# A change to a kernel

A Trainium2 kernel in raw Bass. Each change is traced through the code before it is run; then its result is given, and at the end why.

## The inputs

From the reference program:

~~~python
D_MODEL = 1024
BATCH = 1
SEQ = 512
DEPTH = 1
N_MIXERS = 2
N_ATTN_LAYERS = (DEPTH + N_MIXERS - 1) // N_MIXERS
N_FOURIER_LAYERS = DEPTH // N_MIXERS
N_DIFF_HEADS = 8
DIFF_HEAD_DIM = D_MODEL // N_DIFF_HEADS // 2
DIFF_V_DIM = 2 * DIFF_HEAD_DIM
Q_BLOCK = 128
N_FOURIER_GROUPS = 4
FOURIER_GROUP_DIM = D_MODEL // N_FOURIER_GROUPS
N_EXPERT_GROUPS = 4
EXPERTS_PER_GROUP = 4
N_EXPERTS = N_EXPERT_GROUPS * EXPERTS_PER_GROUP
EXPERT_TOP_K = 2
D_EXPERT = D_MODEL // 2
N_ADA = 6
ADA_INIT_SCALE = 0.5
EPS = 1e-6
CHUNK = 64
FOX_HEADS = 8
FOX_HEAD_DIM = 64
FOX_WIDTH = FOX_HEADS * FOX_HEAD_DIM
RWKV_HEADS = 8
RWKV_HEAD_DIM = 64
RWKV_WIDTH = RWKV_HEADS * RWKV_HEAD_DIM
W_LORA = 64
A_LORA = 64
G_LORA = 128
GN_EPS = 64e-5
PEER_HEADS = 8
PEER_N_KEYS = 128
PEER_N_EXPERTS = PEER_N_KEYS * PEER_N_KEYS
PEER_HALF = 128
PEER_TOPK = 16
PEER_TOKEN_BLOCK = 128
DN_ALPHA = (2 * DEPTH) ** 0.25
DN_BETA = (8 * DEPTH) ** -0.25
LN_EPS = 1e-5
_drawn_inputs = setup_inputs
def setup_inputs(seed=0):
    out = dict(first_inputs(seed))
    for name, value in second_inputs(seed + 1).items():
        if name != "x":
            out[name + "_2"] = value
    return out
def setup_inputs(seed=0):
    import zlib
    import numpy as np
    out = dict(_drawn_inputs(seed))
    spreads = {}
    factors = {'norm_mix': 5.221,
     'norm_ffn': 4.347,
     'attn_lam_q1': 3.978,
     'attn_lam_k1': 5.337,
     'attn_lam_q2': 7.913,
     'attn_lam_k2': 8.0,
     'attn_subln': 5.272,
     'router_group_b': 8.0,
     'router_expert_b': 8.0,
     'fox_f_bias_2': 37.088,
     'rwkv_w2_2': 8.0,
     'rwkv_k_k_2': 42.693,
     'rwkv_k_a_2': 4.1,
     'rwkv_ln_g_2': 4.932,
     'rwkv_ln_b_2': 33.058,
     'ln1_b_2': 4.093,
     'ln2_b_2': 5.685}
    for name, (base, spread) in spreads.items():
        noise = np.random.default_rng([zlib.crc32(name.encode()), seed]).standard_normal(out[name].shape)
        drawn = base * np.exp(spread * noise) if base else spread * noise
        out[name] = __import__('jax').numpy.asarray(drawn.astype(out[name].dtype))
    for name, factor in factors.items():
        out[name] = (out[name] * factor).astype(out[name].dtype)
    return out
~~~

## The kernel

This version passes the check below. Parts that the changes do not touch are left out, as marked.

~~~python
import math
from contextlib import ExitStack, contextmanager
import numpy as np
import concourse.bass as bass
from concourse import mybir
F32 = mybir.dt.float32
F32R = mybir.dt.float32r
I32 = mybir.dt.int32
U32 = mybir.dt.uint32
ALU = mybir.AluOpType
ACT = mybir.ActivationFunctionType
AX = mybir.AxisListType
P = 128
D = 1024
T = 512
KT = D // P
TT = T // P
HEADS = 8
DH = 64
EXPERTS = 16
# ... lines 21 to 28 left out
KEYS = 128
TOPK = 16
OVERFLOW = 7
BLOCKS = EXPERTS + OVERFLOW
# ... lines 33 to 48 left out
        self.eng, self.sem, self.base, self.k, self.reg, self.per = eng, sem, 0, 0, None, 0
# ... lines 50 to 73 left out
RAW = 3
AHEAD = 3
CH = 1024
class Stream:
    def __init__(self, m, segments):
# ... lines 79 to 83 left out
        self.total = n
# ... lines 85 to 97 left out
    def weights(self, pe, name, k, it=0):
        pe.wait_ge(self.m.split_done, self.count(name, k, it, more=1))
        slot = (self.start[name] + k) % AHEAD
        return self.m.w_high[:, slot, :], self.m.w_low[:, slot, :]
    def high(self, act, name, k, it=0):
        n = self.start[name] + k + AHEAD
        if n >= self.total:
            return
        act.wait_ge(self.m.slot_full[n % RAW], self.full(name, k + AHEAD, it))
        self.m.nc.scalar.copy(self.m.w_high[:, n % AHEAD, :], self.m.raw[:, n % RAW, :]
                              ).then_inc(self.m.high_done, 1)
    def low(self, dve, name, k, it=0):
        n = self.start[name] + k + AHEAD
        if n >= self.total:
            return
        dve.wait_ge(self.m.high_done, self.count(name, k, it, more=AHEAD + 1))
        self.m.nc.vector.tensor_tensor(self.m.w_low[:, n % AHEAD, :], self.m.raw[:, n % RAW, :],
                                       self.m.w_high[:, n % AHEAD, :].bitcast(F32), ALU.subtract
                                       ).then_inc(self.m.split_done, 1)
    def load(self, sp, name, k, it=0, first=False):
        rounds, period, parts = self.segments[name]
        slot = (self.start[name] + k) % RAW
        if not first:
            settle(self.m, sp, self.m.split_done, self.count(name, k, it, more=1 - RAW))
        dst, src = parts(self.m.raw[:, slot, :], k, it)
        sp.dma_start(dst, src).then_inc(self.m.slot_full[slot], 16)
    def load_after(self, sp, name, k):
        n = self.start[name] + k + RAW + AHEAD
# ... lines 126 to 128 left out
    def loads(self, sp, *names):
        rounds, period, _ = self.segments[names[-1]]
        lo = self.start[names[0]] + RAW + AHEAD
        hi = min(self.start[names[-1]] + rounds * period + RAW + AHEAD, self.total)
# ... lines 133 to 145 left out
def columns(w, period):
    kt = w.shape[0] // P
    width = CH // kt
    src = w.rearrange("(k p) f -> p k f", p=P)
    def parts(slot, k, it):
        return slot.rearrange("p (k f) -> p k f", k=kt), src[:, :, bass.ds(it * (period * width) + k * width, width)]
    return parts
def wide_columns(w, period):
    src = w.rearrange("(k p) f -> p k f", p=P)
    def parts(slot, k, it):
        return (slot.rearrange("p (k f) -> p k f", f=256),
                src[:, (k % 2) * 4:(k % 2) * 4 + 4, bass.ds(it * (period * P) + (k // 2) * 256, 256)])
    return parts
class Wide:
    RAW, READY, PARTS = 6, 3, 6
    def __init__(self, m, sb):
        self.m = m
        self.raw = sb("wide_raw", [P, self.RAW, 2 * CH])
        self.high_of = sb("wide_high", [P, self.READY, 2 * CH], F32R)
        self.low_of = sb("wide_low", [P, self.READY, 2 * CH], F32R)
# ... lines 166 to 169 left out
    def load(self, sp, n):
        if n >= self.RAW:
            sp.wait_ge(self.lows, n - self.RAW + 1)
        at, part = wide_row(n)
        sp.dma_start(self.raw[:, n % self.RAW, :], self.m.i["w_experts"][ORDER[at] * self.PARTS + part]
                     ).then_inc(self.full[n % self.RAW], 16)
    def load_past(self, pool, n, at):
        pool.wait_ge(self.lows, n - self.RAW + 1)
        o = (ORDER[wide_row(n)[0]] - EXPERTS) * self.PARTS + wide_row(n)[1]
        self.m.nc.gpsimd.indirect_dma_start(
            out=self.raw[:, n % self.RAW, :], out_offset=None, in_=self.m.i["w_experts"].rearrange("n p f -> (n p) f"),
# ... lines 181 to 184 left out
        before = [k for k in range(n % self.RAW, n, self.RAW) if (k in self.past) == (n in self.past)]
        act.wait_ge(sems[n % self.RAW], 16 * (len(before) + 1))
    def high(self, act, n):
# ... lines 188 to 192 left out
        self.m.nc.scalar.copy(self.high_of[:, n % self.READY, :], self.raw[:, n % self.RAW, :]).then_inc(self.highs, 1)
    def low(self, dve, n):
# ... lines 195 to 197 left out
        self.m.nc.vector.tensor_tensor(self.low_of[:, n % self.READY, :], self.raw[:, n % self.RAW, :],
# ... lines 199 to 228 left out
class Ada:
    SLOTS, CHUNKS = 3, 4
    def __init__(self, m, sb):
        self.m = m
        self.raw = sb("ada_raw", [P, self.SLOTS, 2 * D])
        self.cond = sb("ada_cond", [P, D])
        self.full = [m.sem(f"ada_full{n}") for n in range(self.SLOTS)]
        self.used, self.added = m.sem("ada_used"), m.sem("ada_added")
    def load(self, sp, n):
        if n >= self.SLOTS:
            sp.wait_ge(self.used, 2 * (n - self.SLOTS + 1))
        sp.dma_start(self.raw[:, n % self.SLOTS, :], self.m.i["ada_w"][n]).then_inc(self.full[n % self.SLOTS], 16)
    def dots(self, dve, v, c):
        n = ADA_ORDER.index(v) * self.CHUNKS + c
        dve.wait_ge(self.full[n % self.SLOTS], 16 * (n // self.SLOTS + 1))
        for j in range(2):
            rows, at = self.raw[:, n % self.SLOTS, j * D:(j + 1) * D], v * KT + 2 * c + j
            self.m.nc.vector.scalar_tensor_tensor(out=rows, in0=rows, scalar=1.0, in1=self.cond[:], op0=ALU.mult,
                                                  op1=ALU.mult, accum_out=self.m.mod[:, at:at + 1]).then_inc(self.used, 1)
# ... lines 248 to 253 left out
def pack_ada(w):
    return w.T.reshape(6, 4, 2, P, D)[list(ADA_ORDER)].reshape(24, 2, P, D).transpose(0, 2, 1, 3).reshape(24, P, 2 * D)
def opening(nc, m, high, low):
# ... lines 257 to 261 left out
    with nc.Block() as block, ExitStack() as mem:
        sb = lambda n, s: mem.enter_context(nc.sbuf_tensor("op_" + n, s, F32))
# ... lines 264 to 267 left out
        def _(sp):
# ... lines 269 to 271 left out
            sp.dma_start(m.ada.cond[:], m.i["c"].broadcast_to([P, D])).then_inc(c_loaded, 16)
# ... lines 273 to 281 left out
            for n in range(RAW):
                m.stream.load(sp, "attn_qk", n, first=True)
        @block.gpsimd
        def _(pool):
# ... lines 286 to 290 left out
            link(nc.gpsimd.memset(m.halves[:], 0.0))
            link(nc.gpsimd.memset(m.halves[0:DH, 0:DH], 1.0))
            link(nc.gpsimd.memset(m.halves[DH:P, DH:P], 1.0))
# ... lines 294 to 303 left out
        def _(act):
# ... lines 305 to 317 left out
            for n in range(AHEAD):
                m.stream.high(act, "attn_qk", n - AHEAD)
        @block.vector
        def _(dve):
            link = Chain(dve, chain_s)
            dve.wait_ge(cond_made, 1)
            for c in range(Ada.CHUNKS):
                m.ada.dots(dve, 1, c)
            dve.wait_ge(summed, 1)
            nc.vector.tensor_scalar(inv_rms[:], m.ps[:, 0, :], 1.0 / D, EPS, ALU.mult, ALU.add).then_inc(eased, 1)
# ... lines 328 to 335 left out
            for c in range(Ada.CHUNKS):
                m.ada.dots(dve, 0, c)
# ... lines 338 to 350 left out
            for n in range(AHEAD):
                m.stream.low(dve, "attn_qk", n - AHEAD)
def rms_norm(nc, m, name, scale, shift, high, low, keep=False, full=None):
    squared, summed, rooted, chain_s, scaled, highs = (m.sem(f"{name}_{n}") for n in (
        "squared", "summed", "rooted", "chain", "scaled", "highs"))
    with nc.Block() as block, ExitStack() as mem:
# ... lines 357 to 375 left out
        def _(dve):
# ... lines 377 to 381 left out
            link(nc.vector.tensor_scalar(inv_rms[:], m.ps[:, 0, :], 1.0 / D, EPS, ALU.mult, ALU.add))
# ... lines 383 to 395 left out
def inverse_rms(nc, m, name, out):
    squared, summed, averaged, rooted = (m.sem(f"{name}_{n}") for n in ("squared", "summed", "averaged", "rooted"))
    with nc.Block() as block, nc.sbuf_tensor(f"{name}_sq", [P, KT, T], F32) as sq:
# ... lines 399 to 411 left out
        def _(dve):
            dve.wait_ge(summed, 1)
            nc.vector.tensor_scalar(out, m.ps[:, 0, :], 1.0 / D, EPS, ALU.mult, ALU.add).then_inc(averaged, 1)
# ... lines 415 to 443 left out
def qkv_projection(nc, m, high, low, qT, kT, v):
    bank_free, chain_s = m.sem("qkv_bank_free"), m.sem("qkv_chain")
    router_loaded = m.sem("qkv_router_loaded")
    with nc.Block() as block:
        @block.sync
        def _(sp):
            for n in range(RAW, RAW + AHEAD):
# ... lines 451 to 480 left out
        def _(dve):
            link = Chain(dve, chain_s)
            for n in range(16 + 8):
                m.stream.done(dve, "attn_qk", n)
                m.stream.low(dve, "attn_qk", n)
                if n < 16:
                    m.ada.dots(dve, 2 + n // 4, n % 4)
# ... lines 488 to 491 left out
def diff_attention(nc, m, qT, kT, v, xbuf):
# ... lines 493 to 497 left out
    with nc.Block() as block, ExitStack() as mem:
        sb = lambda n, s, dt=F32: mem.enter_context(nc.sbuf_tensor("da_" + n, s, dt))
# ... lines 500 to 509 left out
        empty = sb("empty", [P, D])
# ... lines 511 to 555 left out
        def _(act):
# ... lines 557 to 560 left out
            def exponentials(u):
                for c in range(2):
                    act.wait_ge(biased, 2 * u + c + 1)
                    nc.scalar.activation(e[:, u % 2, c, :], s[:, u % 2, c, :], ACT.Exp, scale=-1.0,
                                         bias=neg_max[:, u % 2, c:c + 1], accum_out=z[:, u % 2, c:c + 1]).then_inc(exped, 1)
# ... lines 566 to 591 left out
        def _(dve):
# ... lines 593 to 595 left out
            def biased_scores(u):
# ... lines 597 to 601 left out
                for c in range(2):
                    dve.wait_ge(scored, 2 * u + c + 1)
                    nc.vector.tensor_tensor_reduce(out=s[:, u % 2, c, :], in0=m.ps[:, 4 * (u % 2) + c, :],
                                                   in1=bias[:, h % 2, at:at + T], scale=-1.0, scalar=-NEG, op0=ALU.add,
                                                   op1=ALU.min, accum_out=neg_max[:, u % 2, c:c + 1]).then_inc(biased, 1)
# ... lines 607 to 626 left out
        sb = lambda n, s: mem.enter_context(nc.sbuf_tensor("hn_" + n, s, F32))
# ... lines 628 to 705 left out
        sb = lambda n, s, dt=F32: mem.enter_context(nc.sbuf_tensor("ro_" + n, s, dt))
# ... lines 707 to 713 left out
        before = sb("before", [P, P])
        at_i, at_f = sb("at_i", [P, 2, EXPERTS], I32), sb("at_f", [P, 2, EXPERTS])
        which_i, which = sb("which_i", [P, OVERFLOW], I32), sb("which", [P, OVERFLOW])
# ... lines 717 to 856 left out
def experts(nc, m, wide, chosen, xbuf, ybuf):
# ... lines 858 to 864 left out
    with nc.Block() as block, ExitStack() as mem:
        sb = lambda n, s, dt=F32: mem.enter_context(nc.sbuf_tensor("ex_" + n, s, dt))
        xs = sb("xs", [P, XS, D])
# ... lines 868 to 870 left out
        y = sb("y", [P, 2, D])
        @block.sync
        def _(sp):
# ... lines 874 to 882 left out
            total = BLOCKS * wide.PARTS
            for b in range(XS):
                load(b)
            for n in range(wide.RAW, total + BEHIND):
                if n < total and n not in wide.past:
# ... lines 888 to 900 left out
        def _(pe):
# ... lines 902 to 928 left out
            def project_out(b, part):
# ... lines 930 to 935 left out
                for j in range(2):
                    f = 2 * (part - 4) + j
                    for half in range(2):
                        last = times(nc, m.ps[:, Y + half, :], [hh[:, f, :], hl[:, f, :]],
                                     [v[:, j * D + half * T:j * D + (half + 1) * T] for v in w],
# ... lines 941 to 964 left out
        def _(act):
# ... lines 966 to 971 left out
            def gate(b):
# ... lines 973 to 990 left out
            gate(0)
# ... lines 992 to 995 left out
            for b in range(1, BLOCKS):
# ... lines 997 to 999 left out
                gate(b)
# ... lines 1001 to 1053 left out
def combine(nc, m, pos, gains, ybuf):
    scaled, summed, turned, added = (m.sem("co_" + n) for n in ("scaled", "summed", "turned", "added"))
    fetched = [m.keep_sem(f"co_fetched{tt}") for tt in range(TT)]
    with nc.Block() as block, ExitStack() as mem:
        sb = lambda n, s: mem.enter_context(nc.sbuf_tensor("co_" + n, s, F32))
        ys, part = sb("ys", [P, TT, 2, D]), sb("part", [P, TT, D])
# ... lines 1060 to 1091 left out
def second_projection(nc, m, gain, high, low, fq, fk, fv, cols, negc, cq):
    bank_free, f_done, f_steps, f_chain, c_ready, c_turned, spread, spread_read, c_read = (m.sem("sp_" + n) for n in (
        "bank_free", "f_done", "f_steps", "f_chain", "c_ready", "c_turned", "spread", "spread_read", "c_read"))
    f_loaded = m.sem("sp_f_loaded")
    scaled, highs, lows = (m.sem("sp_" + n) for n in ("scaled", "highs", "lows"))
    with nc.Block() as block, ExitStack() as mem:
        sb = lambda n, s: mem.enter_context(nc.sbuf_tensor("sp_" + n, s, F32))
# ... lines 1099 to 1220 left out
def fox_attention(nc, m, fq, fk, fv, negc, cq, yf, high, low, sgbuf):
# ... lines 1222 to 1225 left out
    with nc.Block() as block, ExitStack() as mem:
        sb = lambda n, s: mem.enter_context(nc.sbuf_tensor("fa_" + n, s, F32))
# ... lines 1228 to 1282 left out
        def _(act):
# ... lines 1284 to 1292 left out
            def exponential(u):
                h, qt, b, n, rows = unit(u)
                act.wait_ge(maxed, u + 1)
                nc.scalar.activation(e[:, b, 0:n], s[:, b, 0:n], ACT.Exp, bias=neg_max[:, b:b + 1], accum_out=z[:, b:b + 1]
# ... lines 1297 to 1341 left out
def make_masks(nc, m, pool, done, masks):
    link = Chain(pool, done)
    def triangle(out, strict, upper):
        link(nc.gpsimd.tensor_copy(out, m.halves[:]))
# ... lines 1346 to 1348 left out
    for at, strict in ((0, True), (1, False), (2, True), (3, False)):
# ... lines 1350 to 1370 left out
def time_mix_inputs(nc, m, cols, w, masks, high, low, sgbuf):
# ... lines 1372 to 1375 left out
    with nc.Block() as block, ExitStack() as mem:
        sb = lambda n, s: mem.enter_context(nc.sbuf_tensor("ti_" + n, s, F32))
# ... lines 1378 to 1396 left out
        def _(pe):
# ... lines 1398 to 1419 left out
            for f in range(F):
                last = nc.tensor.matmul(m.ps[:, f, :], m.halves[:], t1[:, f, :], start=True, stop=True)
# ... lines 1422 to 1425 left out
            for f in range(F):
                last = nc.tensor.matmul(m.ps[:, f, :], m.halves[:], t1[:, f, :], start=True, stop=True)
# ... lines 1428 to 1541 left out
def recurrence(nc, m, w, masks, yr):
# ... lines 1543 to 1551 left out
    with nc.Block() as block, ExitStack() as mem:
        sb = lambda n, s, dt=F32: mem.enter_context(nc.sbuf_tensor("rc_" + n, s, dt))
# ... lines 1554 to 1561 left out
        S = sb("S", [P, 3, F, DH])
# ... lines 1563 to 1575 left out
        def _(pe):
            def turn(it):
# ... lines 1578 to 1581 left out
                for n, src in enumerate((w.b, w.k, w.v)):
                    for f in range(F):
                        last = nc.tensor.transpose(m.ps[:, TURN_AT[n], f * P:(f + 1) * P], src[:, f, tokens(it)], m.ident[:])
# ... lines 1585 to 1702 left out
        def _(act):
# ... lines 1704 to 1708 left out
            def token_majors(it):
                if it >= 2:
                    act.wait_ge(yo_done, it - 1)
                for n, dst in enumerate((Bt, Ct, Vt)):
                    act.wait_ge(turned, it * 3 + n + 1)
                    nc.scalar.copy(dst[:, it % 2, :], m.ps[:, TURN_AT[n], :]).then_inc(tm_read, 1)
# ... lines 1715 to 1835 left out
def merge_to_norm(nc, m, w, yf, yr, yf_parts, yr_parts, cols, spare, t, sgbuf, merged):
    names = ("summed", "centred", "squared", "spread", "eased", "logged", "rooted", "scaled", "shifted", "timed", "yf_high",
             "yf_low", "yr_high", "yr_low", "gated", "paired", "added", "m_high", "m_low", "x_made", "x_summed", "mean_made",
             "x_centred", "x_squared", "x_eased", "x_rooted")
    (summed, centred, squared, spread, eased, logged, rooted, scaled, shifted, timed, yf_high, yf_low, yr_high, yr_low,
# ... lines 1841 to 1846 stand in the diff
    with nc.Block() as block:
        @block.sync
        def _(sp):
            for n in range(4):
                if n < 3:
                    sp.dma_start(cols[:, 4 * n:4 * n + 4, 1:T + 1], sgbuf[4 * n:4 * n + 4].rearrange("n p t -> p n t")
                                 ).then_inc(sg_loaded[n], 16)
                    continue
# ... lines 1855 to 1860 stand in the diff
                if k == 0:
                    pe.wait_ge(yf_low, 4)
                v = [x.rearrange("p (k f) -> p k f", k=4) for x in m.stream.weights(pe, "merge", k)]
# ... lines 1864 to 1883 left out
            for f in range(F):
                nc.tensor.matmul(m.ps[:, f, :], m.halves[:], yr[:, f, :], start=True, stop=True).then_inc(summed, 1)
            fox(0)
            for f in range(F):
                pe.wait_ge(squared, f + 1)
                nc.tensor.matmul(m.ps[:, f, :], m.halves[:], t[:, f, :], start=True, stop=True).then_inc(spread, 1)
# ... lines 1890 to 1948 left out
        def _(dve):
# ... lines 1950 to 2009 left out
            nc.vector.tensor_scalar(mean, m.ps[:, MEAN, :], 1.0 / D, None, ALU.mult).then_inc(mean_made, 1)
# ... lines 2011 to 2014 left out
            nc.vector.tensor_scalar(rstd, m.ps[:, SPREAD, :], 1.0 / D, LN_EPS, ALU.mult, ALU.add).then_inc(x_eased, 1)
DENSE = (0, 1)
SPARSE = (2, 3)
DT = len(DENSE) * P
# ... lines 2019 to 2034 stand in the diff
        for k in range(len(some) - 1):
            one(k, *some[k])
        link(one(len(some) - 1, *some[-1]))
    val, idx, rest, top = table.val, table.idx, table.rest, table.scores
    every(lambda k, tt, a: nc.vector.max(val[:, tt, a, 0:8], top[:, tt, a, :]))
    every(lambda k, tt, a: nc.vector.match_replace(rest[:, k, :], val[:, tt, a, 0:8], top[:, tt, a, :], NEG))
# ... lines 2041 to 2052 stand in the diff
        self.keys = piece(row(32), 2 * HEADS * KEYS).rearrange("p (h k) -> p h k", k=KEYS)
        self.q = piece(row(40), 4 * DT).rearrange("p (n t) -> p n t", t=DT)
        self.scores = piece(row(96), TT * 2 * HEADS * KEYS).rearrange("p (t h k) -> p t h k", t=TT, k=KEYS)
        self.ln2 = piece(0, 2 * D).rearrange("p (n d) -> p n d", d=D)
        self.y = piece(row(8), len(DENSE) * D).rearrange("p (n d) -> p n d", d=D)
        at = [row(WORK_AT)]
# ... lines 2059 to 2073 left out
        self.eq = work(HEADS * K * K).rearrange("p (h a k) -> p h a k", h=HEADS, k=K)
        self.gsum = work(HEADS).rearrange("p (h o) -> p h o", o=1)
        self.i, self.j, self.g = (work(TT * HEADS * K).rearrange("p (t h k) -> p t h k", t=TT, k=K) for _ in range(3))
        more = place("tb_ring", [P, TABLES - RAW, CH], F32, offset=m.w_at)
# ... lines 2078 to 2094 stand in the diff
            sp.wait_ge(self.used, k - TABLES + 1)
        elif k < RAW:
            sp.wait_ge(self.q_used, max(n + 1 for n in range(QUERIES) if n % RAW == k))
        src = self.m.i["u"][k] if k < KEYS else self.m.i["v"][k - KEYS]
        sp.dma_start(self.ring[k % TABLES], src).then_inc(self.full[k % TABLES], 16)
    def rows(self, pe, k):
        pe.wait_ge(self.full[k % TABLES], 16 * (k // TABLES + 1))
        return self.ring[k % TABLES]
class Sparse:
# ... lines 2104 to 2115 stand in the diff
            m.sem("sp_" + x) for x in ("flat_made", "consumed", "activated", "weighted", "started", "spare_free"))
    def slot(self, g):
        return g % GATHERS if g < DOTS else (g - DOTS) % LATE_GATHERS
    def rows(self, g):
        return (self.ring + self.late)[self.slot(g)]
    def which(self, g):
        return divmod(g, SLOTS_EACH) if g < DOTS else ((g - DOTS) % len(SPARSE), (g - DOTS) // len(SPARSE))
    def turn(self, g):
        return len([k for k in range(g) if self.slot(k) == self.slot(g)])
    def gather(self, pool, g):
        before = [k for k in range(g) if self.slot(k) == self.slot(g)]
        tile, s = self.which(g)
        if before:
            pool.wait_ge(self.consumed, before[-1] + 1)
        if g in FLAT_AT:
            pool.wait_ge(self.flat_made, FLAT_AT.index(g) + 1)
        if g == DOTS + GATHERS:
            pool.wait_ge(self.spare_free, 1)
        src = self.m.i["u_rows"] if g < DOTS else self.m.i["v"].rearrange("i j d -> (i j) d")
        self.m.nc.gpsimd.indirect_dma_start(
            out=self.rows(g), out_offset=None, in_=src,
            in_offset=bass.IndirectOffsetOnAxis(ap=self.flat[:, tile, s:s + 1], axis=0)).then_inc(self.full[self.slot(g)], 16)
    def dot(self, dve, g):
        tile, s = self.which(g)
# ... lines 2140 to 2146 stand in the diff
        if g >= DOTS + len(SPARSE):
            dve.wait_ge(self.consumed, g - len(SPARSE) + 1)
        self.m.nc.vector.scalar_tensor_tensor(out=self.x[:, tile, :], in0=self.rows(g),
                                              scalar=self.coef[:, tile, s:s + 1], in1=self.x[:, tile, :],
                                              op0=ALU.mult, op1=ALU.add).then_inc(self.consumed, 1)
    def start(self, act, tile):
        act.wait_ge(self.consumed, (tile + 1) * SLOTS_EACH)
        self.m.nc.scalar.mul(self.x[:, tile, :], self.x[:, tile, :], ALPHA).then_inc(self.started, 1)
# ... lines 2155 to 2161 stand in the diff
        self.m.nc.vector.tensor_tensor(self.coef[:, tile, at], self.coef[:, tile, at], self.gate[:, tile, at], ALU.mult
                                       ).then_inc(self.weighted, 1)
    def batch(self, n):
        tile, k = divmod(n, SLOTS_EACH // BATCH)
# ... lines 2166 to 2172 stand in the diff
    names = ("scored", "copied", "scaled", "shifted", "keys_loaded", "bank_read", "chain", "diffed", "exped", "chosen", "turned", "turned_read", "far", "placed_i", "placed_j", "gated",
             "uppered", "lowered", "gelu", "merged", "finished", "residual", "scaled_ident", "ln_loaded", "eased", "rooted",
             "normed", "stored")
# ... lines 2176 to 2185 left out
    TILES = (*DENSE, *SPARSE)
    EARLY_DOTS, ROW_DOTS = dots_between()
    with nc.Block() as block, ExitStack() as mem:
# ... lines 2189 to 2195 stand in the diff
            return m.xT[:, at:at + 2, DT:T].rearrange("p k (a i) -> p k a i", i=P)
        def one_hot(q, side, k):
            return m.xT[:, (q % 2) * 4 + side * 2 + k // 2, DT + (k % 2) * P:DT + (k % 2 + 1) * P]
        def use_of(n):
            return n + 2 * len([k for k in X_AFTER if n > k])
        def quads_before(r):
            return min(max(r - FIRST_QUAD, 0), QUADS)
        def rows_before(q):
            return FIRST_QUAD + q + 1
        def placed_at(q):
            return divmod(q * QUAD, P)
        def gates_of(tt):
            if tt in SPARSE:
                return sparse.gate[:, SPARSE.index(tt), :].rearrange("p (h k) -> p h k", k=K)
            return table.g[:, tt]
# ... lines 2211 to 2217 stand in the diff
                if k == KEYS + 40:
                    sp.wait_ge(table.used, KEYS + 30)
                    for n in range(2):
                        sp.dma_start(table.ln2[:, n, :], m.i["ln2"][n:n + 1, :].broadcast_to([P, D])).then_inc(ln_loaded, 16)
            for n, tt in enumerate(TILES):
                sp.wait_ge(normed, n + 1)
                y = table.y[:, n, :] if n < len(DENSE) else sparse.x[:, n - len(DENSE), :]
# ... lines 2225 to 2227 left out
        def _(pool):
            for g in range(2 * DOTS):
                sparse.gather(pool, g)
        @block.tensor
        def _(pe):
            def queries(n):
# ... lines 2234 to 2241 left out
                last.then_inc(table.q_used, 1)
# ... lines 2243 to 2258 left out
            def hidden(r):
# ... lines 2260 to 2262 left out
                else:
                    pe.wait_ge(bank_read, use_of(QUERIES - 1) + 1)
# ... lines 2265 to 2268 left out
            def turn(n):
                pe.wait_ge(chosen, n + 1)
                for k, src in enumerate((table.i, table.j, table.g)):
                    last = nc.tensor.transpose(m.ps[:, TURN + n, k * P:(k + 1) * P],
                                               src[:, DENSE[n]].rearrange("p h k -> p (h k)"), m.ident[:])
                last.then_inc(turned, 1)
            def gate(q):
                pe.wait_ge(placed_i, q + 1)
                pe.wait_ge(placed_j, q + 1)
                if q == 0:
                    pe.wait_ge(copied, QUERIES)
# ... lines 2280 to 2286 left out
            def product(r):
                v = table.rows(pe, KEYS + r)
                if r >= FIRST_QUAD + 1:
                    pe.wait_ge(merged, r - FIRST_QUAD)
# ... lines 2291 to 2299 left out
            def add_x():
                pe.wait_ge(scaled_ident, 1)
                for n in range(len(DENSE)):
                    for k in range(KT):
                        last = nc.tensor.matmul(m.ps[:, Y + 2 * n + k // 4, (k % 4) * P:(k % 4 + 1) * P],
                                                m.xT[:, k, n * P:(n + 1) * P], alpha[:], start=False, stop=False,
# ... lines 2306 to 2309 left out
            for n in range(1, QUERIES + 1):
                if n < QUERIES:
# ... lines 2312 to 2315 left out
            for r in range(KEYS):
                hidden(r)
                if r in TURN_ROWS:
                    turn(TURN_ROWS.index(r))
                if FIRST_QUAD <= r < FIRST_QUAD + QUADS:
                    gate(r - FIRST_QUAD)
# ... lines 2322 to 2328 left out
        def _(act):
            shift = [m.v("ln1_b")[:, k:k + 1] for k in range(KT)]
            def x_turned(n):
                for half in range(2):
                    act.wait_ge(turned, 2 * n + half + 1)
                    nc.scalar.copy(sparse.x[:, n, half * T:(half + 1) * T], m.ps[:, (X_TURNS[n] + half) % 4, :]
                                   ).then_inc(bank_read, 1)
            def row(r):
                act.wait_ge(table.used, r + 1)
                n = QUAD * quads_before(r)
                if n:
                    k = r - FIRST_QUAD - 1
                    if k >= KEPT:
                        act.wait_ge(merged, k - KEPT + 1)
                    ins = nc.scalar.activation(kept[:, k % KEPT, 0:n], m.ps[:, HID + r % 2, 0:n], ACT.Gelu)
                if n < DT:
                    ins = nc.scalar.activation(made[:, r, n:DT], m.ps[:, HID + r % 2, n:DT], ACT.Gelu)
# ... lines 2346 to 2381 left out
            for n in range(QUERIES + 1):
                if n < QUERIES:
                    act.wait_ge(table.q_used, n + 1)
# ... lines 2385 to 2395 left out
            nc.scalar.mul(alpha[:], m.ident[:], ALPHA).then_inc(scaled_ident, 1)
            for r in range(KEYS):
                row(r)
                if r in EXP_ROWS:
                    exponentials(EXP_ROWS.index(r))
                if r - 1 in TURN_ROWS:
                    turned_out(TURN_ROWS.index(r - 1))
                if r == FIRST_QUAD - 1:
                    act.wait_ge(turned_read, 4 * len(DENSE))
                    place(0)
                if FIRST_QUAD <= r < FIRST_QUAD + QUADS:
                    q = r - FIRST_QUAD
# ... lines 2408 to 2410 left out
            for tile in range(len(SPARSE)):
                for batch in range(tile * SLOTS_EACH // BATCH, (tile + 1) * SLOTS_EACH // BATCH):
                    sparse.activate(act, batch)
                sparse.start(act, tile)
# ... lines 2415 to 2418 left out
        def _(dve):
            link = Chain(dve, chain_s)
            made_dots = [0]
            def dots(n):
                for _ in range(n):
                    if made_dots[0] in (0, SLOTS_EACH):
                        dve.wait_ge(bank_read, X_TURNS[made_dots[0] // SLOTS_EACH] + 2)
                    if made_dots[0] < DOTS:
                        sparse.dot(dve, made_dots[0])
                        made_dots[0] += 1
            early = iter(EARLY_DOTS)
            def step():
                dots(next(early))
# ... lines 2432 to 2434 left out
            def choose(tt, h0, h1, step):
# ... lines 2436 to 2496 left out
                if tt in SPARSE:
                    i, j = (x[:, tt, hs].rearrange("p h k -> p (h k)") for x in (table.i, table.j))
                    link(nc.vector.scalar_tensor_tensor(out=j, in0=i, scalar=float(KEYS), in1=j, op0=ALU.mult, op1=ALU.add))
                    nc.vector.tensor_copy(sparse.flat[:, SPARSE.index(tt), h0 * K:h1 * K], j).then_inc(sparse.flat_made, 1)
            def softmax(n):
# ... lines 2502 to 2504 left out
                link(nc.vector.tensor_reduce(gsum[:], g, AX.X, ALU.add))
                link(nc.vector.reciprocal(gsum[:], gsum[:]))
                ins = nc.vector.tensor_tensor(g, g, gsum[:].to_broadcast([P, HEADS, K]), ALU.mult)
# ... lines 2508 to 2526 left out
            def merge(r):
                n, k = QUAD * quads_before(r), r - FIRST_QUAD - 1
                dve.wait_ge(gelu, r + 1)
                dve.wait_ge(uppered, quads_before(r))
                nc.vector.tensor_tensor(made[:, r, 0:n], kept[:, k % KEPT, 0:n], made[:, r, 0:n], ALU.mult
# ... lines 2532 to 2545 left out
            for n, tt in enumerate(DENSE):
                for a in range(0, 2 * HEADS, 4):
                    dve.wait_ge(copied, HH + a + 4)
                    first_tops(nc, link, table, [(tt, k) for k in range(a, a + 4)])
                    step()
                if n:
# ... lines 2552 to 2557 stand in the diff
                q = r - FIRST_QUAD
                if r > FIRST_QUAD:
                    merge(r)
                if q + 1 < QUADS:
                    place(q + 1)
                dots(ROW_DOTS[r] // 2)
                if 1 <= q <= QUADS:
                    lower(q - 1)
                dots(ROW_DOTS[r] - ROW_DOTS[r] // 2)
            dots(DOTS)
            for n in range(len(DENSE), TT):
                softmax(n)
            def moments(n):
# ... lines 2571 to 2573 left out
                for half in range(2):
                    ins = nc.vector.bn_stats(stats[:, tt, half, :], m.ps[:, Y + 2 * n + half, :] if tt in DENSE
                                             else sparse.x[:, SPARSE.index(tt), half * T:(half + 1) * T])
# ... lines 2577 to 2579 left out
            def normalise(n):
# ... lines 2581 to 2583 left out
                whole = (m.ps[:, Y + 2 * n:Y + 2 * n + 2, :].rearrange("p a f -> p (a f)") if tt in DENSE
                         else sparse.x[:, SPARSE.index(tt), :])
                y = table.y[:, n, :] if tt in DENSE else sparse.x[:, SPARSE.index(tt), :]
# ... lines 2587 to 2593 left out
            dve.sem_inc(sparse.spare_free, 1)
            half = SLOTS_EACH // BATCH
            for g in range(DOTS, 2 * DOTS):
                tile, s = sparse.which(g)
                if tile == 0 and s % BATCH == 0:
                    for batch in (s // BATCH, half + s // BATCH):
                        sparse.weigh(dve, batch)
                        if batch == half + s // BATCH:
                            dve.wait_ge(sparse.weighted, 2 * (s // BATCH + 1))
                    if g == DOTS:
                        dve.wait_ge(sparse.started, len(SPARSE))
                sparse.add(dve, g)
# ... lines 2606 to 2610 left out
                    normalise(n)
            dve.wait_ge(sparse.consumed, 2 * DOTS)
            moments(2)
# ... lines 2614 to 2622 stand in the diff
    w = i["w_in"]
    return {
        "attn_qk": (1, 16, columns(i["attn_w_in"][:, 0:2 * D], 16)),
        "attn_v": (1, 8, wide_columns(i["attn_w_in"][:, 2 * D:3 * D], 8)),
        "attn_out": (1, 8, columns(i["attn_w_out"], 8)),
        "fox_qk": (1, 8, columns(w[:, 0:D], 8)),
        "fox_v": (1, 4, wide_columns(w[:, FOX_V:FOX_F], 4)),
        "rwkv_in": (1, 14, columns(w[:, RWKV_AT:GATE_AT], 14)),
        "gates": (1, 2 * KT, columns(w[:, GATE_AT:GATE_AT + 2 * D], 2 * KT)),
        "merge": (1, KT, merge_parts(i["p_fox"], i["p_rwkv"])),
        "w_o": (1, 8, columns(i["w_o"], 8)),
# ... lines 2634 to 2649 left out
def build_program(nc, i, out):
# ... lines 2651 to 2653 left out
    def sem(name):
        stage_sems.append(nc.alloc_semaphore(name))
        return stage_sems[-1]
    with ExitStack() as ctx:
# ... lines 2658 to 2661 left out
        sb = allocate(ctx)
        m = Shared()
        m.nc, m.i, m.sem, m.keep_sem = nc, i, sem, keep_sem
        m.raw = sb("raw", [P, RAW, CH])
        m.w_at = nc.sbuf_base
        m.w_high, m.w_low = pair(ctx, "w", [P, AHEAD, CH])
        m.slot_full = [keep_sem(f"slot_full{n}") for n in range(RAW)]
        m.high_done, m.split_done, m.chunk_done, m.settled = (
            keep_sem(n) for n in ("high_done", "split_done", "chunk_done", "settled"))
        m.stream = Stream(m, segments(i))
# ... lines 2672 to 2676 left out
        xbuf, ybuf = (nc.dram_tensor(n, (SLOTS, D), F32, kind="Internal").ap() for n in ("xbuf", "ybuf"))
        with ExitStack() as early:
            sb = allocate(early)
            m.halves, m.xT, m.rstd = sb("halves", [P, P]), sb("xT", [P, KT, T]), sb("rstd", [P, T])
            with ExitStack() as first:
                sb = allocate(first)
# ... lines 2683 to 2685 left out
                with ExitStack() as mem:
                    m.oT = allocate(mem)("oT", [P, HEADS, T])
                    with ExitStack() as inner:
                        sb = allocate(inner)
                        qT, kT, v = sb("qT", [P, HEADS, T]), sb("kT", [P, HEADS, T]), sb("v", [P, TT, D])
# ... lines 2691 to 2698 left out
                with ExitStack() as mem:
# ... lines 2700 to 2702 left out
                    with ExitStack() as inner:
                        wide = Wide(m, allocate(inner))
                        with ExitStack() as normed:
                            sb = allocate(normed)
                            h, rows = sb("h2", [P, KT, T]), sb("rows", [P, TT, D])
# ... lines 2708 to 2712 left out
            with ExitStack() as mem:
                sb = allocate(mem)
                yf, yr = sb("yf", [P, 4, T]), sb("yr", [P, 4, T])
                with ExitStack() as inner:
# ... lines 2717 to 2736 left out
                    merged = pair(inner, "merged", [P, KT, T])
                    with ExitStack() as parts:
                        merge_to_norm(nc, m, w, yf, yr, pair(parts, "yf", [P, 4, T]), pair(parts, "yr", [P, 4, T]), cols,
                                      wide16, w.b, sgbuf, merged)
            with ExitStack() as mem:
                sb = allocate(mem)
                table = Table(m, sb)
                sparse = Sparse(m, sb)
                peer(nc, m, sparse, table, out)
def lay_out(x):
    tile = lambda v: np.asarray(v).reshape(-1, P).T
    src = {"norm_mix": "norm_mix", "norm_ffn": "norm_ffn", "norm_final": "norm_final", "ln1_g": "ln1_g_2",
           "ln1_b": "ln1_b_2", "ada_b": "ada_b", "subln": "attn_subln", "mu": "rwkv_mu_2", "w0": "rwkv_w0_2",
           "a0": "rwkv_a0_2", "k_k": "rwkv_k_k_2", "k_a": "rwkv_k_a_2", "r_k": "rwkv_r_k_2", "ln_g": "rwkv_ln_g_2",
           "ln_b": "rwkv_ln_b_2"}
    a = {}
    a["vecs"] = np.concatenate([tile(x[src[n]]) for n, _ in VEC_NAMES], 1)
    a["lams"] = np.concatenate([np.asarray(x["attn_lam_" + n]) for n in ("q1", "k1", "q2", "k2")], 1)
    a["xT"] = np.asarray(x["x"])[0].T
    a["c"] = np.asarray(x["c"]).reshape(1, D)
# ... lines 2757 to 2759 left out
    a["router_w"] = np.concatenate([np.asarray(x["router_group_w"])[0],
                                    np.asarray(x["router_expert_w"])[0].reshape(D, EXPERTS)], 1)
    a["router_b"] = np.concatenate([np.asarray(x["router_group_b"]),
                                    np.asarray(x["router_expert_b"]).reshape(1, EXPERTS)], 1)
    gate, up = (np.asarray(x["expert_w_" + n])[0].reshape(EXPERTS, 2, 4, P, T).transpose(0, 1, 3, 2, 4) for n in ("gate", "up"))
    down = np.asarray(x["expert_w_down"])[0].reshape(EXPERTS, 2, 2, P, D).transpose(0, 1, 3, 2, 4)
    a["w_experts"] = np.concatenate([w.reshape(EXPERTS, 2, P, 2 * CH) for w in (gate, up, down)], 1).reshape(
        EXPERTS * Wide.PARTS, P, 2 * CH)
# ... lines 2768 to 2772 left out
    for n in ("p_fox", "p_rwkv", "w_o", "peer_w_q"):
        a[n] = np.asarray(x[n + "_2"])[0]
    a["keys"] = np.asarray(x["peer_sub_keys_2"])[0].transpose(3, 0, 1, 2).reshape(P, 2 * HEADS * KEYS)
    a["u"] = np.asarray(x["peer_u_2"])[0].reshape(KEYS, KEYS, KT, P).transpose(0, 3, 2, 1).reshape(KEYS, P, D)
    a["v"] = np.asarray(x["peer_v_2"])[0].reshape(KEYS, KEYS, D)
# ... lines 2778 to 2780 left out
def kernel(**inputs):
# ... lines 2782 to 2787 left out
    out = nc.dram_tensor("out", (T, D), F32, kind="ExternalOutput").ap()
    build_program(nc, i, out)
    r = run_bass_kernel_spmd(nc, [{"in_" + n: a for n, a in arrays.items()}], core_ids=[0])
    return r.results[0]["out"].reshape(1, T, D)
~~~

## The check

Each version is built for the chip and then run in the instruction-level simulator with its race detector on. The run must end, and the outputs must be finite and agree with the reference within bounds. A version can fail by a data race, a semaphore race, a deadlock, NaN or inf, wrong values, a read of memory that it has not written, or a refusal by the build. The simulator fills memory that was never written with NaN and refuses most reads of bytes that still belong to an earlier tile.

## Change 1, to the kernel above

~~~diff
--- before.py
+++ after.py
@@ -1841,6 +1841,7 @@
      gated, paired, added, m_high, m_low, x_made, x_summed, mean_made, x_centred, x_squared, x_eased,
      x_rooted) = (m.sem("om_" + n) for n in names)
     sg_loaded = [m.sem(f"om_sg_loaded{n}") for n in range(4)]
+    m.q_full = [m.sem(f"om_q_full{n}") for n in range(RAW)]
     F, FOX, MEAN, SPREAD = 4, 4, 0, 1
     mean, rstd = t[:, 0, :], m.rstd[:]
     sg = [cols[:, n, 1:T + 1] if n < 14 else spare[:, n - 14, :] for n in range(2 * KT)]
@@ -1855,6 +1856,9 @@
                 sp.dma_start(cols[:, 12:14, 1:T + 1], sgbuf[12:14].rearrange("n p t -> p n t")).then_inc(sg_loaded[n], 16)
                 sp.dma_start(spare[:, 0:2, :], sgbuf[14:16].rearrange("n p t -> p n t")).then_inc(sg_loaded[n], 16)
             m.stream.loads(sp, "merge", "w_o")
+            sp.wait_ge(m.split_done, m.stream.total)
+            for n in range(RAW):
+                load_queries(m, sp, n)
         @block.tensor
         def _(pe):
             def fox(k):
@@ -2019,16 +2023,16 @@
 SLOTS_EACH = HEADS * TOPK
 QUAD = 4
 QUADS = DT // QUAD
-FIRST_QUAD = 60
+FIRST_QUAD = 57
 PAIRS = 64
 STRIPS = ((0, 1, 16), (1, 3, 8), (4, 4, 4), (8, 8, 1))
 BATCH = 16
 TABLES = 4
 DOTS = len(SPARSE) * SLOTS_EACH
-GATHERS = 5
-LATE_GATHERS = 9
+GATHERS = 7
+LATE_GATHERS = 11
 QUERIES = 4 * HEADS
-KEPT = 3
+KEPT = 2
 WORK_AT = 60
 def first_tops(nc, link, table, some):
     def every(one):
@@ -2041,12 +2045,14 @@
     every(lambda k, tt, a: nc.vector.max(val[:, tt, a, 8:16], rest[:, k, :]))
     every(lambda k, tt, a: nc.vector.max_index(idx[:, tt, a, 0:8], val[:, tt, a, 0:8], top[:, tt, a, :]))
     every(lambda k, tt, a: nc.vector.max_index(idx[:, tt, a, 8:16], val[:, tt, a, 8:16], rest[:, k, :]))
+def load_queries(m, sp, n):
+    dst, src = columns(m.i["peer_w_q"], 2 * HEADS)(m.raw[:, n % RAW, :], n % (2 * HEADS), 0)
+    sp.dma_start(dst, src).then_inc(m.q_full[n % RAW], 16)
 class Table:
     def __init__(self, m, sb):
         self.m = m
         self.made = sb("tb_made", [P, KEYS, DT])
         place = m.nc.alloc_sbuf_tensor_at
-        self.query_parts = columns(m.i["peer_w_q"], 2 * HEADS)
         words = self.made[:].rearrange("p r t -> p (r t)")
         row = lambda n: n * DT
         piece = lambda at, n: words[:, at:at + n]
@@ -2078,17 +2084,12 @@
         self.ring = [m.raw[:, n, :] for n in range(RAW)] + [more[:, n, :] for n in range(TABLES - RAW)]
         self.full = [m.sem(f"tb_full{n}") for n in range(TABLES)]
         self.used = m.sem("tb_used")
-        self.q_full = [m.sem(f"tb_q_full{n}") for n in range(RAW)]
         self.q_used = m.sem("tb_q_used")
     def load_queries(self, sp, n):
-        if n >= RAW:
-            sp.wait_ge(self.q_used, n - RAW + 1)
-        else:
-            sp.wait_ge(self.m.split_done, self.m.stream.total)
-        dst, src = self.query_parts(self.m.raw[:, n % RAW, :], n % (2 * HEADS), 0)
-        sp.dma_start(dst, src).then_inc(self.q_full[n % RAW], 16)
+        sp.wait_ge(self.q_used, n - RAW + 1)
+        load_queries(self.m, sp, n)
     def queries(self, pe, n):
-        pe.wait_ge(self.q_full[n % RAW], 16 * (n // RAW + 1))
+        pe.wait_ge(self.m.q_full[n % RAW], 16 * (n // RAW + 1))
         return self.m.raw[:, n % RAW, :].rearrange("p (c f) -> p c f", c=KT)
     def load(self, sp, k):
         if k >= TABLES:
@@ -2104,12 +2105,16 @@
     def __init__(self, m, sb):
         self.m = m
         n = len(SPARSE)
+        at = m.nc.sbuf_base
+        sb("sp_more", [P, (GATHERS - 2 * AHEAD + TABLES - RAW) * D - T])
+        rows = m.nc.alloc_sbuf_tensor_at("sp_rows_more", [P, GATHERS - 2 * AHEAD + TABLES - RAW, D], F32, offset=at - 4 * T)
         self.x = sb("sp_x", [P, n, D])
         self.flat = sb("sp_flat", [P, n, SLOTS_EACH], I32)
-        self.gate, self.dots, self.coef = (sb("sp_" + x, [P, n, SLOTS_EACH]) for x in ("gate", "dots", "coef"))
-        ring = m.nc.alloc_sbuf_tensor_at("sp_rows", [P, GATHERS, D], F32, offset=m.w_at + (TABLES - RAW) * CH * 4)
+        self.gate, self.coef = (sb("sp_" + x, [P, n, SLOTS_EACH]) for x in ("gate", "coef"))
+        inside = 2 * AHEAD - TABLES + RAW
+        ring = m.nc.alloc_sbuf_tensor_at("sp_rows", [P, inside, D], F32, offset=m.w_at + (TABLES - RAW) * CH * 4)
         spare = m.xT[:].rearrange("p k t -> p (k t)")
-        self.ring = [ring[:, k, :] for k in range(GATHERS)]
+        self.ring = [ring[:, k, :] for k in range(inside)] + [rows[:, k, :] for k in range(GATHERS - inside)]
         self.late = [spare[:, k * D:(k + 1) * D] for k in range(LATE_GATHERS - GATHERS)]
         self.full = [m.keep_sem(f"sp_full{k}") for k in range(LATE_GATHERS)]
         self.flat_made, self.consumed, self.activated, self.weighted, self.started, self.spare_free = (
@@ -2140,7 +2145,7 @@
         dve.wait_ge(self.full[self.slot(g)], 16 * (self.turn(g) + 1))
         rows = self.rows(g)
         self.m.nc.vector.scalar_tensor_tensor(out=rows, in0=rows, scalar=1.0, in1=self.x[:, tile, :], op0=ALU.mult,
-                                              op1=ALU.mult, accum_out=self.dots[:, tile, s:s + 1]).then_inc(self.consumed, 1)
+                                              op1=ALU.mult, accum_out=self.coef[:, tile, s:s + 1]).then_inc(self.consumed, 1)
     def add(self, dve, g):
         tile, s = self.which(g)
         dve.wait_ge(self.full[self.slot(g)], 16 * (self.turn(g) + 1))
@@ -2155,7 +2160,7 @@
     def activate(self, act, batch):
         act.wait_ge(self.consumed, (batch + 1) * BATCH)
         tile, at = self.batch(batch)
-        self.m.nc.scalar.activation(self.coef[:, tile, at], self.dots[:, tile, at], ACT.Gelu).then_inc(self.activated, 1)
+        self.m.nc.scalar.activation(self.coef[:, tile, at], self.coef[:, tile, at], ACT.Gelu).then_inc(self.activated, 1)
     def weigh(self, dve, batch):
         dve.wait_ge(self.activated, batch + 1)
         tile, at = self.batch(batch)
@@ -2166,7 +2171,7 @@
         return tile, slice(k * BATCH, (k + 1) * BATCH)
 def dots_between():
     first, choice = [0, 1, 1, 0, 1, 1, 0, 1, 1, 1], [1, 1, 1, 1, 2, 1, 2, 1, 2, 1]
-    early = 4 * [3] + first + choice + 2 * (4 * [3] + choice)
+    early = 4 * [3] + first + choice + 2 * (4 * [3] + choice) + [6]
     rows = [2 + r % 2 if r > FIRST_QUAD else 0 for r in range(KEYS)]
     return early, rows
 def peer(nc, m, sparse, table, out):
@@ -2189,7 +2194,7 @@
         sb = lambda n, s, dt=F32: mem.enter_context(nc.sbuf_tensor("pe_" + n, s, dt))
         kept = sb("kept", [P, KEPT, DT])
         less_i, at_j, gain, less_g = (sb(n, [P, len(DENSE), P]) for n in ("less_i", "at_j", "gain", "less_g"))
-        alpha, gsum = sb("alpha", [P, P]), sb("gsum", [P, HEADS, 1])
+        alpha, gsum = m.halves, sb("gsum", [P, HEADS, 1])
         stats, mean, root = sb("stats", [P, TT, 2, 6]), sb("mean", [P, TT, 2]), sb("root", [P, TT, 1])
         def one_hots(q, side):
             at = (q % 2) * 4 + side * 2
@@ -2211,7 +2216,7 @@
         @block.sync
         def _(sp):
             sp.dma_start(keys, m.i["keys"].rearrange("p (h k) -> p h k", k=KEYS)).then_inc(keys_loaded, 16)
-            for n in range(QUERIES):
+            for n in range(RAW, QUERIES):
                 table.load_queries(sp, n)
             for k in range(2 * KEYS):
                 table.load(sp, k)
@@ -2552,6 +2557,7 @@
                     softmax(n - 1)
                 choose(tt, 0, HEADS, step)
             softmax(len(DENSE) - 1)
+            step()
             dve.wait_ge(turned_read, 4 * len(DENSE))
             place(0)
             for r in range(FIRST_QUAD, KEYS):
@@ -2614,9 +2620,9 @@
             moments(3)
             normalise(2)
             normalise(3)
-EXP_ROWS = (36, 53, 125, 126)
+EXP_ROWS = (30, 47, 125, 126)
 DIFFED_AT = (4, 5, 2, 3)
-TURN_ROWS = (52, 57)
+TURN_ROWS = (48, 54)
 FLAT_AT = (0, SLOTS_EACH // 2, SLOTS_EACH)
 NORM_AT = (2 * DOTS - 32, 2 * DOTS - 16)
 def segments(i):
~~~

### Trace

1. Hunks in order.
   - `merge_to_norm`: `m.q_full` (3 stage semaphores). The sync queue ends with a wait on `split_done` and 3 query loads into `m.raw`.
   - Constants: `FIRST_QUAD` 60→57, `GATHERS` 5→7, `LATE_GATHERS` 9→11, `KEPT` 3→2.
   - `load_queries` becomes a free function; `Table` loses `query_parts` and `q_full`.
   - `Sparse`: new `sp_more`; `sp_rows_more` at a fixed offset; `sp_dots` folded into `coef`; ring of 5 + 2 rows.
   - `dot` and `activate` work in `coef`.
   - `dots_between` gains `[6]`; `alpha` becomes `m.halves`; peer loads start at `RAW`; one more `step()`.
   - `EXP_ROWS` (30, 47, ...), `TURN_ROWS` (48, 54).

2. Can the three early query loads hit `m.raw` while it is still read? The removed branch waited on `split_done >= m.stream.total`; `sp.wait_ge(m.split_done, m.stream.total)` restates it. `low` reads `raw` and increments `split_done`, after waiting for `high_done`, so the total covers both readers of every chunk. Can it block? The old peer made the same wait, and peer's printed vector code makes no `low`, so the count is reached by the earlier block. Nothing on the sync queue follows it there.

3. Does `om_q_full` survive into peer? It comes from `m.sem`, and the helper that may free `stage_sems` is not printed. From the `merge_to_norm` call to `peer` every line of `build_program` is printed and none frees anything. `queries(0)` waits 16, `queries(3)` waits 32 on slot 0, and `load_queries(3)` waits `q_used >= 1`. The counts agree with one load per slot per turn.

4. Row schedule. `QUADS` = 256 / 4 = 64, so quads run at r = 57..120, inside 128. ACT runs `turned_out(0)` at r = 49 and `turned_out(1)` at r = 55, then `place(0)` at r = 56 waits `turned_read >= 8`. PE turns at 48 and 54; `exponentials` run at 30 and 47, ahead of the matching turn. Work rows begin at made row 60, and ACT passes r = 56 only after the turns have read i, j and g. No cycle appears among printed lines.

5. `KEPT` = 2. Row 58 gives k = 0, slot 0; row 60 gives k = 2 and waits `merged >= 1`; row 127 gives k = 69, slot 1, and waits 68. The merge of r-2 does not depend on row r, so two slots suffice.

6. Early dots: 12 + 7 + 13 + 2·25 = 82, plus 6 = 88. Rows 58..127 add 35·5 = 175, so 263 covers 256, and `dot` is capped at `DOTS`. The list gains one entry for one more `step()`.

7. In-place `coef`. `dot` g writes column s; `activate(batch)` waits `(batch + 1) * 16` consumed; `weigh` waits `activated`. Later dots touch other columns. ScalarE reading and writing one SBUF range in place is an ordinary elementwise operation.

8. `alpha` over `m.halves`: [P, P], the same shape. ACT writes it and `add_x` waits `scaled_ident`. No printed peer line reads `halves` as the old constant.

9. Gather turns. Slot 5 takes g = 5, 12, ..., 250, then 261, 272. g = 5 has no predecessor and waits only through the queue for g = 0's `flat_made >= 1`. g = 12 waits `consumed >= 6`. g = 261 waits `consumed >= 251`. g = 263 is the first in slot 7 and waits `spare_free`; the late rows are 4·1024 = 4096 words, all of xT. The counts hold.

10. Addresses. `inside` = 6 - 4 + 3 = 5: w_at + 4096 + 5·4096 ends exactly at the six w chunks. `rows` has 2 rows, 8192 bytes. `sp_more` owns 2·1024 - 512 = 1536 words, 6144 bytes, from `at`. The offset is `at - 4 * T`, so rows span [at - 2048, at + 6144). The first 2048 bytes, the lower half of slot 5, belong to whatever was allocated just before `at`.

11. What is that? `table = Table(m, sb)` comes just before `Sparse(m, sb)`. The only printed stack allocation in `Table` is `self.made = sb("tb_made", [P, KEYS, DT])`; `place` takes fixed offsets and `piece` cuts views of made. `m.rstd` is exactly T words, but it was allocated before `made`, 131072 bytes lower. Part of `Table.__init__` is not printed, so another allocation there cannot be excluded.

12. On the printed allocation, the 512 words are made rows 126 and 127. `scores` starts at row(96) and holds 8192 words, 32 rows, so its tail is the scores of tile 3, entries 12..15. Gather 5 waits for the first `flat_made` only; `FLAT_AT` puts tile 3's at g = 128. No wait ties gather 5 to the readers of that tail in `first_tops`. Later, merge writes `made[:, r, 0:n]` for r = 126 and 127, and PE consumes those rows in the products. Gather 261's own wait is `consumed >= 251`, and neither row is protected from it.

13. Would another small `Table` scratch save it? `table.rest`, if [P, 4, KEYS], is also 512 words, but `first_tops` on the dense tiles uses it between `step()` calls that consume gathers, so it is still live. Only a scratch dead before gather 5 would do, and none is printed.

14. Space. The net growth is 6144 - 1024 (dots) - 512 (alpha) - 1024 (kept) = 3584 bytes. The full total includes unseen tensors and cannot be formed, so no refusal is claimed.

15. Weighing. Query prefetch, counts, row schedule and in-place `coef` close. The 2048-byte overhang of `sp_rows_more` does not: on the printed allocations it lands in live `made`/`scores`, with a gather DMA unordered against engine accesses. The race detector would meet that before wrong values reach the output. The doubt is the unprinted part of `Table`, where a dead scratch could make the overlap deliberate. The forecast is a data race, with moderate confidence.

Verdict before the run: it fails with a data race (chance of passing: 45 in 100).

### Result

The version failed with a data race.

~~~text
RaceCondition: Single-core race (core 0)
WRITE(sp_rows_more_13503) without proper synchronization with prior op WRITE(tb_made) which is Activation instruction #905, but this WRITE is only synchronized with Activation instructions through #893. The current op is SDMA packets on SWDGE queue 0 (qPoolDynamic) engines 0,1,2,3,4,5,6,7,8,9,10,11,12,13,14,15 (#63 on engine 0).
Prior Instruction I-19239 : ACT TensorCopy wait:S[pe_scored]>=13 out=[dt.float32@tb_made_set+30208:[[32768, 128], [2048, 2], [1, 128]]] in=[dt.float32@ps_set+2048:[[4096, 128], [1, 256]]]  update:S[pe_copied]++1
Current Instruction I-14110 :  PL DMACopy out=[dt.float32@sp_rows_more_13503_set:[[2048, 128], [1, 1024]]] in=[dt.float32@in_u_rows_set:[[1024, 16384], [1, 1024]], dt.int32@sp_flat_set+5:[[256, 128], [1, 1]], R[Pool_last_index_14108]] queue=qPoolDynamic mode=Copy oob_is_err=True cce_op=AluOpType.bypass single_packet=False ant_dge_precooked=False  update:S[sp_full5]+=16
~~~

## Trying a fix

Step 12 found it. `ACT TensorCopy` writes `tb_made`; its second block starts at 30208 + 2048 = 32256, row 126, under `sp_rows_more`, the gather signalling `sp_full5`. The T words borrowed below `at` fit `m.rstd`, so `Sparse` must be allocated before `Table`.

~~~diff
--- before.py
+++ after.py
@@ -2747,6 +2747,6 @@
             with ExitStack() as mem:
                 sb = allocate(mem)
+                sparse = Sparse(m, sb)
                 table = Table(m, sb)
-                sparse = Sparse(m, sb)
                 peer(nc, m, sparse, table, out)
 def lay_out(x):
~~~

With `Sparse` first, `at` likely follows `m.rstd`, whose T words equal the borrowed 2048 bytes; `made` then lies beyond `sp_more`. The space total stays the same. The risk is a late peer read of `m.rstd` in left-out lines. It is likely used only to form the normalised input, before the scores and the first `flat_made`, which orders gather 5. A left-out allocation after `rstd` or a hidden second fault remains possible. Chance of passing: 80 in 100.

The patched version passed the check.

The run confirms that moving `Sparse` ahead clears the race and that the check reaches its end; the patched version was not run on a chip. It cures the fault by address, adds no wait and gives up nothing. That the overhang falls on `m.rstd`, dead by gather 5, rests on left-out lines, as "likely" says. "`Sparse` must be allocated before `Table`" is too strong: reserving both rows whole from `at` would also separate them, if space allows.

## Why change 1 failed

A buffer placed at a fixed offset owns only the bytes that are reserved for it. Here the bytes below `at` belong to the tensor allocated just before, so each gather into them must be ordered with that tensor's uses and must not destroy a value that is still needed. Before the change all five gather rows lay inside the w area, clear of `tb_made`. The message shows the missing order: gather 5 is synchronised with ACT only through instruction #893, and the score copy is #905. A chip would likely be harmed (not run): the Trainium skill's architecture page calls unsynchronised access to the same memory a real hazard.

The trace in hindsight. The verdict before the run was right. Steps 10 to 12 decided it and hold: the 2048-byte overhang, `tb_made` in front of it, and gather 5 unordered with tile 3's scores. Step 12 named the readers of those scores; the message pairs the gather with the ACT copy that writes them, which the step did not name. Step 2's "Nothing on the sync queue follows it there" is too broad, since the three query loads follow that wait.

Step 11's doubt, that an unprinted allocation in `Table` might lie between, is settled by the message: the overlap is with `tb_made`. Step 13 rested on a guessed shape for `table.rest`. The second fault of step 12, gather 261 against made rows 126 and 127, was not reached by the failing run; the patched version does not have it, because the overhang has left `tb_made`.

To carry over. Where a buffer is placed at a fixed offset that reaches back before the current allocation base, work out which tensor ends there from the order of the allocations, and check that every write through the buffer is ordered with that tensor's uses of those bytes and destroys no value that is still needed.
